# A change to a kernel

A Trainium2 kernel in raw Bass. Each change is traced through the code before it is run; then its result is given, and at the end why.

## The inputs

From the reference program:

~~~python
D_MODEL = 1024
BATCH = 1
SEQ = 1024
DEPTH = 2
N_MIXERS = 3
NORM_EPS = 1e-6
ROPE_THETA = 10000.0
RET_HEADS = 4
RET_QK_DIM = D_MODEL // RET_HEADS
RET_V_DIM = 2 * D_MODEL // RET_HEADS
RET_CHUNK = 128
LRU_WIDTH = -(-(4 * D_MODEL // 3) // 256) * 256
LRU_BLOCKS = 8
LRU_BLOCK_W = LRU_WIDTH // LRU_BLOCKS
LRU_C = 8.0
CONV_WIDTH = 4
SWA_HEAD_DIM = 64
SWA_Q_HEADS = D_MODEL // SWA_HEAD_DIM
SWA_KV_HEADS = 4
SWA_GROUP = SWA_Q_HEADS // SWA_KV_HEADS
SWA_WINDOW = 128
SWA_BLOCK = 128
FFN_HIDDEN = -(-(8 * D_MODEL // 3) // 256) * 256
N_RET = len(range(0, DEPTH, N_MIXERS))
N_LRU = len(range(1, DEPTH, N_MIXERS))
N_SWA = len(range(2, DEPTH, N_MIXERS))
kernel_name = 'hybrid_retention_rglru_swa_sink_decoder'
~~~

The reference program's inputs, by name, type and shape:

~~~text
x: float32 [1, 1024, 1024]
positions: int32 [1, 1024]
mix_norm: float32 [2, 1024]
ffn_norm: float32 [2, 1024]
final_norm: float32 [1024]
ret_w_in: float32 [1, 1024, 6144]
ret_w_out: float32 [1, 2048, 1024]
lru_w_in: float32 [1, 1024, 3072]
lru_conv_w: float32 [1, 4, 1536]
lru_conv_b: float32 [1, 1536]
lru_w_r: float32 [1, 8, 192, 192]
lru_b_r: float32 [1, 8, 192]
lru_w_i: float32 [1, 8, 192, 192]
lru_b_i: float32 [1, 8, 192]
lru_lambda: float32 [1, 1536]
lru_w_out: float32 [1, 1536, 1024]
swa_w_qkv: float32 [0, 1024, 1536]
swa_b_qkv: float32 [0, 1536]
swa_sinks: float32 [0, 16]
swa_w_out: float32 [0, 1024, 1024]
swa_b_out: float32 [0, 1024]
ffn_w_gu: float32 [2, 1024, 5632]
ffn_w_down: float32 [2, 2816, 1024]
~~~

## The kernel

This version passes the check below. Parts that the changes do not touch are left out, as marked.

~~~python
from collections import namedtuple
from contextlib import ExitStack
import concourse.bass as bass
from concourse import mybir
from concourse.alu_op_type import AluOpType as ALU
ACT = mybir.ActivationFunctionType
AX_X = mybir.AxisListType.X
F32 = mybir.dt.float32
F32R = mybir.dt.float32r
I32 = mybir.dt.int32
P = 128
D = 1024
S = 1024
KT = D // P
SB = S // P
# ... lines 16 to 18 left out
DK = D // HEADS
DV = 2 * D // HEADS
# ... lines 21 to 75 left out
RET = -1
FIRST = {RET: NOTHING, 0: counts(0, 0), 1: counts(1, GROUPS_OF_4[0])}
# ... lines 78 to 127 left out
HN_ACT = ([(w, k) for k in FOUR for w in ("Q11h", "q11")] + [(w, k) for k in FOUR for w in ("Q21h", "q21")]
          + [("T1h", 0), ("q12", 0), ("q12", 1), ("T1h", 1), ("T1h", 2), ("q12", 2), ("T1h", 3), ("q12", 3)]
# ... lines 130 to 141 left out
def ht_bank(layer, i):
    return (HT_BANK_RET if layer == RET else HT_BANK)[i]
# ... lines 144 to 148 left out
class Tally:
# ... lines 150 to 153 left out
    def end(self, turns):
        assert self.n - self.start == self.per, (self.n - self.start, self.per)
        self.n = self.start + self.per * turns
# ... lines 157 to 163 left out
def build(nc, x, positions, mix_norm, ffn_norm, final_norm, ret_w_in, ret_w_out, lru_w_in, lru_conv_w,
# ... lines 165 to 167 left out
    with ctx:
# ... lines 169 to 180 left out
        with ExitStack() as one:
            turns_i = sb("turns_i", S, I32, one)
        X = sb("residual", SB * D)
# ... lines 184 to 187 left out
        ssq, rstd, invf, small = sb("ssq", 16), sb("rstd", 8), sb("invf", 1), sb("small", 72)
# ... lines 189 to 197 left out
        t_a, t_b = over(0, "h_sum_a", 4 * 512), over(32, "h_sum_b", 4 * 512)
# ... lines 199 to 202 left out
        cos_t, sin_t = over(0, "cos", S), over(4, "sin", S)
# ... lines 204 to 208 left out
        pos = over(40, "pos", S, I32)
        ang, tmp, rs, rc = (X[:, i * S:(i + 1) * S] for i in (1, 2, 3, 4))
# ... lines 211 to 221 left out
        fn = over(56 + 8 * H_Q11, "final_gain", D)
# ... lines 223 to 225 left out
        T = sb("tmp", 3 * 512)
        dk = sb("square", 640)
        with ExitStack() as one:
            xn = sb("xn", SB * D, F32, one)
# ... lines 230 to 233 left out
        ps = ctx.enter_context(nc.psum_tensor("ps", [P, 8 * BANK], F32))
# ... lines 235 to 246 left out
        def o_and_g(q):
            if ROWS_IN[q] == 0:
                return rows_raw[0][:], rows_raw[1][:]
            at = 4 * D if ROWS_IN[q] == 1 else 0
            return X[:, at:at + 2 * D], X[:, at + 2 * D:at + 4 * D]
# ... lines 252 to 256 left out
        def bank(e, a=0, n=BANK):
# ... lines 258 to 288 left out
        def hn_at(order, what, k, layer):
            if layer == RET and order is HN_ACT:
# ... lines 291 to 294 left out
        def t_cut(k):
            return slice(k * 512, (k + 1) * 512)
# ... lines 297 to 343 left out
        n_sq, n_sq_dve, n_var, n_root, n_rstd = (
            sem("n_sq"), sem("n_sq_dve"), sem("n_var"), sem("n_root"), sem("n_rstd"))
        xn_dve, xn_act, h_rounded = sem("xn_dve"), sem("xn_act"), sem("h_rounded")
        table_arg = sem("table_arg")
        pos_in, mask_in, decay_in, rope_in = sem("pos_in"), sem("mask_in"), sem("decay_in"), sem("rope_in")
# ... lines 349 to 359 left out
        f_summed, f_whi, f_wready = sem("f_summed"), sem("f_whi"), sem("f_wready")
# ... lines 361 to 363 left out
        hn_full, hn_act, hn_dve, hn_pool = sem("hn_full"), sem("hn_act"), sem("hn_dve"), sem("hn_pool")
# ... lines 365 to 377 left out
        def _(sp):
            def x_blocks(first, end):
                for s in range(first, end):
                    sp.dma_start(X[:, s * D:(s + 1) * D], x[0, s * P:(s + 1) * P, :]).then_inc(x_in[s], 16)
# ... lines 382 to 395 left out
            def in_rows(r):
                kind, h, i = IN_ORDER[r]
                a = {"q": h * DK, "k": D + h * DK, "v": 2 * D + h * DV + i * 2 * P,
                     "g": 2 * D + HEADS * DV + h * DV + i * 2 * P}[kind]
# ... lines 400 to 481 left out
            def x_again(half):
                for s in range(4 * half, 4 * half + 4):
                    sp.dma_start(X[:, s * D:(s + 1) * D], x[0, s * P:(s + 1) * P, :]).then_inc(x_back[half], 16)
            def retention():
# ... lines 486 to 495 left out
                sp.dma_start(pos[:], positions.to_broadcast([P, S])).then_inc(pos_in, 16)
                sp.dma_start(invf[:], inv_freq).then_inc(pos_in, 16)
# ... lines 498 to 645 left out
            sp.dma_start(fn[:], final_norm.rearrange("(a n) -> a n", a=1).to_broadcast([P, D]))\
              .then_inc(fn_in, 16)
            for s in range(LAST_BLOCK):
# ... lines 649 to 652 left out
                sp.dma_start(out[0, s * P:(s + 1) * P, :], X[:, s * D:(s + 1) * D]).then_inc(out_done, 16)
            at = LAST_BLOCK * D
            sp.wait_ge(out_dve, len(BY_DVE) + 1)
            sp.dma_start(out[0, LAST_BLOCK * P:S, 0:512], X[:, at:at + 512]).then_inc(out_done, 16)
            sp.wait_ge(out_act, len(BY_ACT) + 1)
            sp.dma_start(out[0, LAST_BLOCK * P:S, 512:D], X[:, at + 512:at + D]).then_inc(out_done, 16)
            sp.wait_ge(out_done, 16 * (SB + 1))
        @block.gpsimd
        def _(pool):
# ... lines 662 to 717 left out
            def first_units(layer):
# ... lines 719 to 725 left out
                def seen(u, p):
                    pool.wait_ge(f_wready, units + AT_FIRST[u, p] + 1)
                def summed(u, p):
                    pool.wait_ge(f_summed, first_sums(n, u, p))
                def sum_1(u):
                    landed(u, 1)
                    landed(u, 2)
                    f_add(f_in_sum(u), raws[u][1], raws[u][2], ALU.add)
                def sum_3(u):
                    landed(u, 0)
                    summed(u, 1)
                    f_add(raws[u][1], raws[u][0], raws[u][1], ALU.subtract)
                def sum_2(u):
                    seen(u, 0)
                    summed(u, 2)
                    f_add(raws[u][0], f_in_sum(u), raws[u][0], ALU.subtract)
                def sum_4(u):
                    seen(u, 4)
                    summed(u, 3)
                    f_add(raws[u][3], raws[u][0], raws[u][3], ALU.subtract)
                if layer == RET:
                    landed(0, 0)
                    lower(0, 0, raws[0][0])
                    landed(1, 0)
                    lower(1, 0, raws[1][0])
                    landed(0, 3)
                    lower(0, 4, raws[0][3])
                    sum_1(0)
                    sum_1(1)
                    landed(1, 3)
                    lower(1, 4, raws[1][3])
                    lower(0, 1, f_in_sum(0))
                    lower(1, 1, f_in_sum(1))
# ... lines 759 to 766 stand in the diff
                    sum_4(0)
                    sum_4(1)
                    lower(0, 5, raws[0][2])
                    summed(0, 6)
                    lower(0, 6, raws[0][3])
                    lower(1, 5, raws[1][2])
                    summed(1, 6)
                    lower(1, 6, raws[1][3])
                    return
                pool.wait_ge(f_wready, units)
                sum_1(0)
                lower(0, 0, raws[0][0])
                sum_3(0)
                lower(1, 0, raws[1][0])
                sum_2(0)
                landed(0, 3)
                lower(0, 4, raws[0][3])
                sum_1(1)
                sum_3(1)
                sum_2(1)
                landed(1, 3)
                lower(1, 4, raws[1][3])
                sum_4(0)
                lower(0, 1, f_in_sum(0))
                lower(1, 1, f_in_sum(1))
                sum_4(1)
                lower(0, 2, raws[0][1])
                lower(1, 2, raws[1][1])
                summed(0, 3)
                lower(0, 3, raws[0][0])
                summed(1, 3)
                lower(1, 3, raws[1][0])
                lower(0, 5, raws[0][2])
# ... lines 800 to 804 left out
            def down_units(n):
# ... lines 806 to 808 left out
                def seen(p, j):
                    pool.wait_ge(f_wready, units + 2 * p + j + 1)
# ... lines 811 to 817 left out
                def sum_t3(j):
                    seen(D_A11, j)
                    pool.wait_ge(f_summed, sums + 2 + j + 1)
                    f_add(f_in_raw(j), f_in_sum(j), f_in_raw(j), ALU.subtract)
                def sum_t4(j):
                    seen(D_A12, j)
# ... lines 824 to 870 left out
            first_units(RET)
# ... lines 872 to 902 left out
            for s in BY_ACT:
                c = slice(s * D, (s + 1) * D)
                pool.wait_ge(n_sq, 56 + s + 1)
                nc.gpsimd.tensor_tensor(X[:, c], X[:, c], fn[:], ALU.mult).then_inc(x_gained, 1)
            c = slice(LAST_BLOCK * D + 512, (LAST_BLOCK + 1) * D)
            pool.wait_ge(f_ev, LAST.ev + 10 + 2 * SB)
            nc.gpsimd.tensor_tensor(r3(0), X[:, c], fn[:, 512:D], ALU.mult).then_inc(x_gained, 1)
        @block.tensor
        def _(pe):
# ... lines 912 to 966 left out
            def norm_and_tile(u0, banks):
                e0 = JB_NORM[2]
                def transposes(i):
# ... lines 970 to 980 left out
                    for s in range(4):
                        c = (NORM_2[q] * 4 + s) * D + k * P
# ... lines 983 to 1003 left out
            def transposes(layer, i):
# ... lines 1005 to 1007 left out
                def left(what, of):
# ... lines 1009 to 1014 left out
                    else:
                        pe.wait_ge(hn_act, hn_at(HN_ACT, "q12", of, layer))
                        pe.wait_ge(hn_dve, hn_at(HN_DVE, "T1", of, layer))
                if layer == RET:
# ... lines 1019 to 1032 left out
                if k == 0:
                    if layer == RET:
# ... lines 1035 to 1038 left out
                    if hf and layer != RET:
# ... lines 1040 to 1069 left out
            def first_products(layer):
                n, which = FIRST[layer], 2 * layer + 1
                def seen(act_of=None, dve_of=None, pool_of=None):
                    if act_of is not None:
                        pe.wait_ge(hn_act, hn_at(HN_ACT, *act_of, layer))
                    if dve_of is not None:
                        pe.wait_ge(hn_dve, hn_at(HN_DVE, *dve_of, layer))
                    if pool_of is not None:
                        pe.wait_ge(hn_pool, hn_at(HN_POOL, *pool_of, layer))
                if layer == RET:
                    product(n, 0, 0, AT_FIRST, lambda k: seen(("Q11h", k), ("Q11l", k)))
                    transposes(layer, 7)
                    seen(("q11", 0))
                    product(n, 1, 0, AT_FIRST)
                    again(n, 0, 4)
                    product(n, 0, 4, AT_FIRST, lambda k: seen(("Q21h", k), ("Q21l", k)))
                    for i in range(8, 12):
                        transposes(layer, i)
                    again(n, 1, 4)
                    product(n, 1, 4, AT_FIRST)
                    for i in range(12, 16):
                        transposes(layer, i)
                else:
                    pe.wait_ge(psum_free, by_halves(which, 1, 4) + 1)
                    seen(("q11", 3), ("Q11l", 3))
                    product(n, 0, 0, AT_FIRST)
                    seen(("q21", 0), ("Q21l", 0))
                    product(n, 1, 0, AT_FIRST)
                    for i in range(8, 12):
                        transposes(layer, i)
                    again(n, 0, 4)
                    seen(("q21", 3), ("Q21l", 3))
                    product(n, 0, 4, AT_FIRST)
                    for i in range(12, 16):
                        transposes(layer, i)
# ... lines 1105 to 1110 stand in the diff
                seen(None, ("Q22l", 1))
                product(n, 1, 2, AT_FIRST)
                seen(None, ("Q22l", 3))
                product(n, 0, 3, AT_FIRST, lambda k: seen(("T2h", k), ("T2l", k)))
                seen(None, ("Q22l", 2))
                product(n, 1, 3, AT_FIRST)
                again(n, 0, 5, True)
                product(n, 0, 5, AT_FIRST, lambda k: seen(("T4h", k), ("T4l", k)))
                again(n, 0, 6, True)
                seen(("Q22h", 2))
                product(n, 0, 6, AT_FIRST)
                for p in (5, 6):
                    again(n, 1, p, True)
                    product(n, 1, p, AT_FIRST)
            def ffn(layer):
                def tile(n, u):
                    for p in range(PRODUCTS):
                        if p < 4:
                            if u < 2:
                                pe.wait_ge(f_ev, n.ev - SB + 4 * u + p + 1)
                            else:
                                tile_read(n, u - 2, p)
                        again(n, u, p)
                        product(n, u, p)
                def down(n, nh, k, s, w, added=None, first=False):
                    if k == 0 and added is not None:
                        pe.wait_ge(f_ev, added)
                    elif k == 0:
                        b = s if w is None else 2 * s + nh
                        tile_read(n, b // 4, b % 4, first)
                    at = k * S + s * P
                    b = (s if w is None else 2 * s + nh) % 8
                    w_h, w_l = f_unit(2 * PRODUCTS + (2 * nh + k if w is None else 2 * k + nh), w is not None)
                    return three(ps[:, b * BANK:(b + 1) * BANK], fa_hi[:, at:at + P], fa_lo[:, at:at + P],
# ... lines 1145 to 1328 left out
            for i in range(7):
                transposes(RET, i)
            pe.wait_ge(cols_ready, 1)
            first_products(RET)
# ... lines 1333 to 1442 left out
        def _(act):
            def full(e):
                act.wait_ge(psum_full, e + 1)
            def square_rows(s, half, into=None):
                c = s * D + half * 512
                into = r3(s) if into is None else into
                nc.scalar.activation(into, X[:, c:c + 512], ACT.Square,
                                     accum_out=ssq[:, half * 8 + s:half * 8 + s + 1]).then_inc(n_sq, 1)
            def load_sqrt():
                nc.scalar.activation(small[:, 71:72], ident[:, 0:1], ACT.Sqrt)
            def root(first, end, turn):
                act.wait_ge(n_var, turn)
                nc.scalar.activation(rstd[:, first:end], ssq[:, first:end],
                                     ACT.Sqrt, bias=eps, scale=1.0 / D).then_inc(n_root, 1)
            def second_norm():
                sq = 24
                (first_a, end_a, turn_a), (first_b, end_b, turn_b) = norm_turns(2)
                def square(s, nh, at):
                    added(act, 2, nh, s)
                    if at >= SB:
                        act.wait_ge(n_sq, sq + s + 1)
                    square_rows(s, nh)
                def scaled(s, half):
                    c = s * D + half * 512
                    nc.scalar.activation(xn[:, c:c + 512], X[:, c:c + 512], ACT.Copy,
# ... lines 1468 to 1475 left out
                for s in range(4):
                    square(s, 0, s)
                for s in range(4, SB):
                    square(s, 1, s)
                for s in range(4, SB):
                    square(s, 0, 4 + s)
# ... lines 1482 to 1486 left out
                for s in range(4):
                    upper(s)
                    square(s, 1, 12 + s)
# ... lines 1490 to 1559 left out
            def norm_by_halves_act(layer, ahead=lambda w: None):
                n, c = 2 * layer + 1, FIRST[layer]
                g0 = C_MIX if layer == RET else C_FFN + layer * 8
                fulls, sq = 16 * (layer + 1), 16 * n - 8
                (_, _, turn_a), (_, _, turn_b) = norm_turns(0 if layer == RET else n)
# ... lines 1565 to 1569 left out
                def from_sum(form, k, src, made):
                    act.wait_ge(hn_dve, hn_at(HN_DVE, made, k, layer))
                    nc.scalar.activation(H_hi[:, h_cut(form, k)], src[:, t_cut(k)], ACT.Copy).then_inc(hn_act, 1)
                def q_12(k):
                    act.wait_ge(hn_dve, hn_at(HN_DVE, "T1", k, layer))
                    from_bank(t_b[:, t_cut(k)], 8 + k)
                def unit(j):
                    act.wait_ge(f_mm, c.mm + j - 3 + 1)
                    w_round_first(c, j)
# ... lines 1579 to 1583 left out
                def scaled(s, half):
                    at = s * D + half * 512
                    nc.scalar.activation(xn_at(half, s), X[:, at:at + 512], ACT.Copy,
# ... lines 1587 to 1592 left out
                        if half:
                            amid(1)
                        scaled(6, half)
                        scaled(7, half)
                if layer == RET:
                    load_sqrt()
                    vectors_in()
                    for s in range(4):
                        act.wait_ge(x_in[s], 16)
                        square_rows(s, 0, junk(s))
                    root(0, 4, turn_a)
                    act.wait_ge(n_rstd, turn_a)
                    for half in range(2):
                        scaled(2, half)
                        scaled(3, half)
                    for j in range(3):
                        w_round_first(c, j)
                    act.wait_ge(cols_ready, 1)
                    act.wait_ge(n_sq, 4)
                    def upper(form, i):
                        from_bank(H_hi[:, h_cut(form, i % 4)], i)
                    def plain(i):
                        act.wait_ge(hn_dve, hn_at(HN_DVE, "Q11l" if i < 4 else "Q21l", i % 4, layer))
                        from_bank(t_q[:, t_cut(i)] if i < 4 else r3(i), i)
                    for k in FOUR:
                        upper(H_Q11, k)
                    plain(0)
                    plain(1)
                    for k in (0, 1, 2):
                        upper(H_Q21, 4 + k)
                    plain(2)
                    plain(3)
                    upper(H_Q21, 7)
                    first_term(c, 0, AT_FIRST)
# ... lines 1627 to 1632 stand in the diff
                            unit(3)
                        else:
                            first_term(c, 1, AT_FIRST)
                            for k in (1, 2, 3):
# ... lines 1637 to 1642 stand in the diff
                    q_12(1)
                    from_sum(H_T1, 1, t_a, "T1")
                else:
                    if layer == 1:
                        for j in range(3):
                            w_round_first(c, j)
                    ahead(31)
                    load_sqrt()
                    for half in range(2):
                        for s in range(4):
                            added(act, n, half, s)
                            if half:
                                act.wait_ge(n_sq, sq + s + 1)
                            square_rows(s, half, junk(s))
                            ahead(32 + s if half == 0 else 37 + s)
                        ahead(36)
                    ahead(41)
                    root(0, 4, turn_a)
                    ahead(48)
                    for k in FOUR:
                        from_bank(H_hi[:, h_cut(H_Q11, k)], k)
                        if k == 0:
                            act.wait_ge(n_sq, sq + 8)
                        from_bank(t_q[:, t_cut(k)], k)
                        ahead(49 + k)
                    for s in range(4, SB):
                        added(act, n, 0, s)
                        square_rows(s, 0, r3(s))
                    ahead(55)
                    for k in FOUR:
                        from_bank(H_hi[:, h_cut(H_Q21, k)], 4 + k)
                        if k == 0:
                            act.wait_ge(n_sq, sq + 12)
                        from_bank(r3(4 + k), 4 + k)
                        ahead(56 + k)
                    ahead(OUT_UNITS)
                    if layer == 0:
                        for j in range(3):
                            w_round_first(c, j)
                    for s in range(4, SB):
                        added(act, n, 1, s)
                        square_rows(s, 1, r3(s - 4))
                    scaled_last()
                    act.wait_ge(n_sq, sq + 16)
                    first_term(c, 0, AT_FIRST)
                    from_sum(H_T1, 0, t_a, "T1")
                    q_12(0)
                    q_12(1)
                    from_sum(H_T1, 1, t_a, "T1")
                    unit(3)
                    first_term(c, 1, AT_FIRST)
                from_sum(H_T1, 2, t_a, "T1")
                q_12(2)
                from_sum(H_T1, 3, t_a, "T1")
# ... lines 1697 to 1711 stand in the diff
                from_sum(H_T2, 2, t_a, "T2")
                from_sum(H_T2, 3, t_a, "T2")
                unit(9)
                for u in range(2):
                    if layer == RET:
                        act.wait_ge(f_mm, AT_FIRST[u, 4] + 1)
                        nc.scalar.activation(in_parts(u)[0], f_bank(u, 0), ACT.Copy).then_inc(r_c11, 1)
                    else:
                        silu_1(c, u, AT_FIRST)
                unit(10)
                for k in FOUR:
                    from_sum(H_T4, k, t_a, "T4")
            def in_first_term(r):
                act.wait_ge(f_mm, PRODUCTS * r + 1)
                act.wait_ge(r_spill[r % 2], 64 * (r // 2))
                nc.scalar.activation(r3(r % 2), in_bank(r, 0), ACT.Copy).then_inc(f_t, 1)
            def in_first_quarter(r):
                act.wait_ge(f_mm, PRODUCTS * r + 5)
                act.wait_ge(r_spill[(r - 1) % 2], 64 * ((r - 1) // 2 + 1))
                nc.scalar.activation(r3(2), in_bank(r, 0), ACT.Silu if IN_ORDER[r][0] == "g" else ACT.Copy)\
                    .then_inc(r_c11, 1)
            def in_silu(r, e, src, out):
                act.wait_ge(f_ev, in_ev(r, e))
                nc.scalar.activation(out, src, ACT.Silu).then_inc(r_sil, 1)
            def turn_table(i, out):
                act.wait_ge(table_arg, i + 1)
                act.wait_ge(hn_dve, hn_at(HN_DVE, "T4l", 3, RET))
                nc.scalar.activation(out[:], (rs, rc)[i], ACT.Sin).then_inc(rope_in, 1)
            def item_rounded(it):
                act.wait_ge(r_qin, 32 * (it + 1))
                if it:
                    act.wait_ge(r_o, 2 * it)
                nc.scalar.activation(iq_hi[:], q_raw[:], ACT.Copy).then_inc(r_qh, 1)
                nc.scalar.activation(ik_hi[:], k_raw[:], ACT.Copy).then_inc(r_qh, 1)
# ... lines 1746 to 1760 left out
            def item_squares(it):
                act.wait_ge(r_ost, 16 * it)
                for blk in range(CHUNK):
                    act.wait_ge(r_o, 2 * it + blk + 1)
                    nc.scalar.activation(o_raw[:, blk * 512:(blk + 1) * 512], bank(4 + blk), ACT.Square,
                                         scale=decayed(it, blk, 1), accum_out=ssq[:, blk:blk + 1]).then_inc(r_osq, 1)
                act.wait_ge(r_osq, 2 * it + 2)
                nc.scalar.activation(rstd[:, 0:CHUNK], ssq[:, 0:CHUNK], ACT.Sqrt, bias=eps, scale=1.0 / DV)\
# ... lines 1769 to 1774 left out
                for blk in range(CHUNK):
                    act.wait_ge(r_ot, 2 * it + blk + 1)
                    nc.scalar.activation(o_raw[:].rearrange("p (d n) -> p d n", d=4)[:, :, blk * P:(blk + 1) * P],
                                         bank(4 + blk).rearrange("p (d n) -> p d n", d=4), ACT.Copy).then_inc(r_oc, 1)
            def rows_upper(q):
                half, h = divmod(q, HEADS)
                act.wait_ge(r_gated, q + 1)
                act.wait_ge(f_mm, PROJECTED + 8 * h + 8 if half else PROJECTED - (0 if h >= 2 else 4))
                nc.scalar.activation(rows_hi[h][:], o_and_g(q)[0], ACT.Copy).then_inc(r_rh, 1)
            def out_round(w):
                if w == 0:
                    act.wait_ge(r_ot, 2 * ITEMS)
                    act.wait_ge(r_rope, 12 * 2 * HEADS)
                elif w == 1:
                    act.wait_ge(r_ost, 16 * ITEMS)
                elif w == 2:
                    act.wait_ge(f_mm, PROJECTED - 1)
                else:
                    act.wait_ge(f_mm, PROJECTED + w - 2)
                act.wait_ge(f_in[w % 8], 16 * (IN_UNITS // 2 + w // 8 + 1))
                nc.scalar.activation(out_ring(w)[0], f_in_raw(w % 8), ACT.Copy).then_inc(f_whi, 1)
            def projected():
                for j in range(11, 17):
                    act.wait_ge(f_mm, j - 2)
                    if j < 14:
                        w_round_first(NOTHING, j)
                    else:
                        tile_round(NOTHING, j)
                for r in range(2, IN_UNITS):
                    kind = IN_ORDER[r][0]
                    for p in range(PRODUCTS):
                        j = PRODUCTS * r + p
                        if p == 0:
                            in_first_term(r)
# ... lines 1809 to 1816 stand in the diff
                        if p == 4 and kind in "vg":
                            in_first_quarter(r)
                        if p == 5 and kind == "g":
                            in_silu(r, E_T6, r3(r % 2), r3(5))
                        if p == 6 and kind == "g":
                            in_silu(r, E_C21, r3(6), r3(4))
                            in_silu(r, E_C12, r3(7), r3(3))
                        if j == FIRST_PART - 1:
                            item_rounded(0)
                        for it, part in PARTS.get(j, ()):
                            if part == 0:
                                item_keys(it)
                            elif part == 1:
                                item_values(it)
                            elif part == 2:
                                item_squares(it)
                            else:
                                item_turned(it)
                            if part == next_rounded(it):
                                item_rounded(it + 1)
                        if j == PROJECTED - 4:
                            rows_upper(0)
                out_round(2)
            def out_ahead(end, done=[3]):
                for w in range(done[0], end):
                    if w in ROWS_AT:
                        rows_upper(ROWS_AT[w])
                    out_round(w)
                done[0] = max(done[0], end)
            def first_chunk(layer, behind):
                n = FIRST[layer]
                for j in (11, 12):
                    multiplied(n, j)
                    w_round_first(n, j)
# ... lines 1851 to 1965 left out
            norm_by_halves_act(RET)
# ... lines 1967 to 2045 left out
            def scaled(s, gained):
                act.wait_ge(n_rstd, norm_turns(4)[s][2])
                act.wait_ge(x_gained, BY_ACT.index(s) + 1 if s in BY_ACT else len(BY_ACT) + 1)
                out_x = X[:, s * D + (512 if s == LAST_BLOCK else 0):(s + 1) * D]
                nc.scalar.activation(out_x, gained, ACT.Copy, scale=rstd[:, s:s + 1]).then_inc(out_act, 1)
            load_sqrt()
            for s, _, turn in norm_turns(4):
# ... lines 2053 to 2055 left out
                nc.scalar.activation(R3[:, s % 4 * D:(s % 4 + 1) * D], X[:, s * D:(s + 1) * D], ACT.Square,
                                     accum_out=ssq[:, s:s + 1]).then_inc(n_sq, 1)
                act.wait_ge(n_sq, 56 + s + 1)
                nc.scalar.activation(rstd[:, s:s + 1], ssq[:, s:s + 1], ACT.Sqrt, bias=eps, scale=1.0 / D)\
                    .then_inc(n_root, 1)
                if s in (3, 5):
                    scaled(s - 2, X[:, (s - 2) * D:(s - 1) * D])
                if s == 6:
                    scaled(5, X[:, 5 * D:6 * D])
            scaled(LAST_BLOCK, r3(0))
        @block.vector
        def _(dve):
            step = Tally(dve_step)
            def link(ins):
                step.up(ins)
                dve.wait_ge(dve_step, step.now())
            def full(e):
                dve.wait_ge(psum_full, e + 1)
            TT, TS, STT = nc.vector.tensor_tensor, nc.vector.tensor_scalar, nc.vector.scalar_tensor_tensor
            def inverse_root(n, first, end, turn):
                if n == 0:
                    dve.wait_ge(n_sq_dve, end)
                dve.wait_ge(n_sq, end if n == 0 else 16 * n - 8 + (2 * end if n % 2 else 12 if first else 16))
                TT(ssq[:, first:end], ssq[:, first:end], ssq[:, 8 + first:8 + end], ALU.add).then_inc(n_var, 1)
                dve.wait_ge(n_root, turn)
                nc.vector.reciprocal(rstd[:, first:end], rstd[:, first:end]).then_inc(n_rstd, 1)
                dve.wait_ge(n_rstd, turn)
            def scaled_2(s, half):
                c = s * D + half * 512
                TS(xn[:, c:c + 512], X[:, c:c + 512], rstd[:, s:s + 1], None, ALU.mult).then_inc(xn_dve, 1)
            def second_norm_begins():
                inverse_root(2, *norm_turns(2)[0])
                for half in range(2):
                    scaled_2(4, half)
                    scaled_2(5, half)
            def second_norm():
                def lower(i):
                    q, k = i // KT, i % KT
                    c = slice(k * S + NORM_2[q] * 512, k * S + (NORM_2[q] + 1) * 512)
                    dve.wait_ge(h_rounded, i + 1)
                    STT(h_lo[:, c], nbank(i), cols[:, C_MIX + 8 + k:C_MIX + 9 + k], h_hi[:, c].bitcast(F32),
                        ALU.mult, ALU.subtract).then_inc(psum_free, 1)
                for i in range(4):
                    lower(i)
                inverse_root(2, *norm_turns(2)[1])
                scaled_2(0, 0)
                scaled_2(1, 0)
                lower(4)
                scaled_2(0, 1)
                scaled_2(1, 1)
# ... lines 2106 to 2147 stand in the diff
                full(e)
                TT(X[:, c], bank(le), X[:, c], ALU.add).then_inc(psum_free, 1)
            def norm_by_halves(layer):
                g0 = C_MIX if layer == RET else C_FFN + layer * 8
                fulls, n = 16 * (layer + 1), 0 if layer == RET else 2 * layer + 1
                (_, _, turn_a), (_, _, turn_b) = norm_turns(n)
                def square(s, half=1):
                    dve.wait_ge(x_in[s], 16)
                    c = s * D + half * 512
                    junk = t_a[:, t_cut(s % 4)] if half else t_b[:, t_cut(s % 4)]
                    STT(junk, X[:, c:c + 512], 1.0, X[:, c:c + 512], ALU.mult, ALU.mult,
                        accum_out=ssq[:, half * 8 + s:half * 8 + s + 1]).then_inc(n_sq_dve if half else n_sq, 1)
                def scaled(half, s):
                    c = s * D + half * 512
                    TS(xn_at(half, s), X[:, c:c + 512], rstd[:, s:s + 1], None, ALU.mult).then_inc(hx_dve, 1)
                def adds(half, nh):
                    for i in range(4):
                        e = by_halves(n, nh, half * 4 + i)
                        if layer == 0:
                            out_add(half, nh, i)
                        else:
                            add(e, i + (4 * nh if half == 0 else 0), half * 4 + i, nh)
                def seen(*what):
                    dve.wait_ge(hn_act, hn_at(HN_ACT, *what, layer))
                def from_bank(out, i, other):
                    k = i % 4 + 4 * (i // 4 % 2)
                    dve.wait_ge(hn_full, fulls + i + 1)
                    b = ht_bank(layer, i)
                    STT(out, ps[:, b * BANK:(b + 1) * BANK], cols[:, g0 + k:g0 + k + 1], other,
                        ALU.mult, ALU.subtract).then_inc(hn_dve, 1)
                def plain(form, k, i, upper):
                    seen(upper, k)
                    c = h_cut(form, k)
                    from_bank(H_lo[:, c], i, H_hi[:, c].bitcast(F32))
                def lower(form, k, src, upper):
                    seen(upper, k)
                    TT(H_lo[:, h_cut(form, k)], src[:, t_cut(k)], H_hi[:, h_cut(form, k)].bitcast(F32),
                       ALU.subtract).then_inc(hn_dve, 1)
                def t_1(k):
                    from_bank(t_a[:, t_cut(k)], 8 + k, t_q[:, t_cut(k)])
                def t_3(k):
                    seen("q12", k)
                    from_bank(t_b[:, t_cut(k)], 12 + k, t_b[:, t_cut(k)])
                def t_4(k):
                    dve.wait_ge(hn_dve, hn_at(HN_DVE, "T2l", k, layer))
                    TT(t_a[:, t_cut(k)], t_a[:, t_cut(k)], r3(4 + k), ALU.subtract).then_inc(hn_dve, 1)
                def t_2(k):
                    dve.wait_ge(hn_dve, hn_at(HN_DVE, "T1l", k, layer))
                    from_bank(t_a[:, t_cut(k)], 12 + k, t_a[:, t_cut(k)])
                if layer == RET:
                    for s in range(4):
                        square(s)
                    inverse_root(n, 0, 4, turn_a)
                    for half in range(2):
                        for s in range(2):
# ... lines 2203 to 2219 stand in the diff
                        adds(0, 0)
                        adds(0, 1)
                    inverse_root(n, 0, 4, turn_a)
                    for half in range(2):
                        for s in range(4):
                            scaled(half, s)
                    adds(1, 0)
                    for k in FOUR:
                        plain(H_Q11, k, k, "q11")
                    for k in (0, 1):
                        plain(H_Q21, k, 4 + k, "q21")
                    adds(1, 1)
                    for k in (2, 3):
                        plain(H_Q21, k, 4 + k, "q21")
                inverse_root(n, 4, SB, turn_b)
                for half in range(2):
                    for s in (4, 5):
                        scaled(half, s)
                if layer == RET:
                    seen("q21", 3)
                for k in FOUR:
                    t_1(k)
                lower(H_T1, 0, t_a, "T1h")
                lower(H_T1, 1, t_a, "T1h")
                t_3(0)
                lower(H_T1, 2, t_a, "T1h")
                lower(H_T1, 3, t_a, "T1h")
                for k in (1, 2, 3):
                    t_3(k)
                for k in (0, 1, 3, 2):
                    t_2(k)
                plain(H_Q22, 0, 12, "Q22h")
                for k in FOUR:
                    lower(H_T3, k, t_b, "T3h")
                plain(H_Q22, 1, 13, "Q22h")
                plain(H_Q22, 3, 15, "Q22h")
                for k in FOUR:
                    lower(H_T2, k, t_a, "T2h")
# ... lines 2258 to 2260 left out
                for k in FOUR:
                    dve.wait_ge(hn_dve, hn_at(HN_DVE, "T4", k, layer))
                    lower(H_T4, k, t_a, "T4h")
# ... lines 2264 to 2275 left out
            def out_add(half, nh, i):
# ... lines 2277 to 2282 left out
                at = (4 * half + i) * D + nh * 512
                TT(X[:, at:at + 512], bank(i + (4 if w == 31 else 0)), X[:, at:at + 512], ALU.add).then_inc(psum_free, 1)
# ... lines 2285 to 2300 left out
            def first_pair_up():
                def less_(u, e):
                    in_less(u, e, AT_FIRST[u, 5 if e == E_C21 else 6] + 1)
                first_sum(RET, 1, E_T5)
                first_sum(RET, 0, E_T7)
                first_sum(RET, 0, E_T6)
                less_(0, E_C21)
                first_sum(RET, 1, E_T7)
                first_sum(RET, 1, E_T6)
# ... lines 2310 to 2312 left out
            def turned(r, first, end):
                at, first_q, c21, c12 = 12 * turned_no(r), in_bank(r, 0), r3(6), r3(7)
                t, o = r3(r % 2), [r3(2 + i) for i in range(4)]
                cs, sn = (cos_t[:, 0:512], cos_t[:, 512:S]), (sin_t[:, 0:512], sin_t[:, 512:S])
# ... lines 2317 to 2366 left out
            def item_outputs(it):
# ... lines 2368 to 2370 left out
                for blk in range(CHUNK):
                    TS(half_of(o_part, blk), bank(4 + blk), decayed(it, blk, 1), rstd[:, blk:blk + 1],
# ... lines 2373 to 2387 left out
            def projected():
                first_pair_up()
                for r in range(2, IN_UNITS):
                    turn = IN_ORDER[r][0] in "qk"
                    for p in range(PRODUCTS):
# ... lines 2393 to 2405 left out
                        turn_arguments(r, p)
# ... lines 2407 to 2580 left out
            def f_add(b, nh, s):
                c = slice(s * D + nh * 512, s * D + (nh + 1) * 512)
                TT(X[:, c], ps[:, b * BANK:(b + 1) * BANK], X[:, c], ALU.add).then_inc(f_ev, 1)
            def lam_min():
                lam = cols[:, C_LAM:C_LAM + 12]
                link(TS(small[:, 24:36], lam, -1.0, None, ALU.mult))
                TT(small[:, 0:12], lam, small[:, 24:36], ALU.min).then_inc(lam_e, 1)
            def lam_log():
                dve.wait_ge(lam_e, 1)
                link(TS(small[:, 24:36], small[:, 24:36], 0.0, None, ALU.max))
                dve.wait_ge(lam_sp, 1)
                z, zz, acc = small[:, 0:12], small[:, 36:48], small[:, 48:60]
                link(TS(z, small[:, 12:24], 2.0, None, ALU.add))
                link(nc.vector.reciprocal(z, z))
                link(TT(z, z, small[:, 12:24], ALU.mult))
                link(TT(zz, z, z, ALU.mult))
                link(TS(acc, zz, 1.0 / 17, 1.0 / 15, ALU.mult, ALU.add))
                for n in (13, 11, 9, 7, 5, 3, 1):
                    link(TT(acc, acc, zz, ALU.mult))
                    link(TS(acc, acc, 1.0 / n, None, ALU.add))
                link(TT(acc, acc, z, ALU.mult))
                link(STT(acc, acc, 2.0, small[:, 24:36], ALU.mult, ALU.add))
                link(TS(cols[:, C_LAM:C_LAM + 12], acc, 4.0, None, ALU.mult))
            norm_by_halves(RET)
# ... lines 2605 to 2613 left out
            def conv(g, base, e0):
                link(take(gc_conv, g))
                for tile in range(GT):
# ... lines 2617 to 2621 left out
                    link(TS(u, ps[:, b:b + S], w(3), w(4), ALU.mult, ALU.add))
                    for back in (1, 2, 3):
                        i = STT(u[:, back:], ps[:, b:b + S - back], w(3 - back), u[:, back:], ALU.mult, ALU.add)
                        if back < 3:
                            link(i)
# ... lines 2627 to 2637 left out
            def gate_chain(g, y_hi, y_lo, meanwhile=lambda nh, blocks: None, early=0):
# ... lines 2639 to 2671 left out
                link(take(gc_gate, g))
                TS(gc_gate[:, 0:3], gc_gate[:, 21:24], -2.0, None, ALU.mult).then_inc(gc_ready, 1)
# ... lines 2674 to 2718 left out
            def final(s):
# ... lines 2720 to 2722 left out
                if s not in BY_ACT:
                    dve.wait_ge(n_rstd, turn)
                    n = 512 if s == LAST_BLOCK else D
                    c = slice(s * D, s * D + n)
                    STT(X[:, c], X[:, c], rstd[:, s:s + 1], fn[:, 0:n], ALU.mult, ALU.mult).then_inc(out_dve, 1)
# ... lines 2728 to 2749 left out
def kernel(**inputs):
# ... lines 2751 to 2759 left out
    y = nc.dram_tensor("out_y", (1, S, D), F32, kind="ExternalOutput").ap()
# ... lines 2761 to 2763 left out
~~~

## The check

Each version is built for the chip and then run in the instruction-level simulator with its race detector on. The run must end, and the outputs must be finite and agree with the reference within bounds. A version can fail by a data race, a semaphore race, a deadlock, NaN or inf, wrong values, a read of memory that it has not written, or a refusal by the build. The simulator fills memory that was never written with NaN and refuses most reads of bytes that still belong to an earlier tile.

## Change 1, to the kernel above

~~~diff
--- before.py
+++ after.py
@@ -759,8 +759,8 @@
                     sum_3(0)
                     sum_3(1)
                     lower(0, 2, raws[0][1])
+                    sum_2(0)
                     lower(1, 2, raws[1][1])
-                    sum_2(0)
                     sum_2(1)
                     lower(0, 3, raws[0][0])
                     lower(1, 3, raws[1][0])
@@ -1105,6 +1105,8 @@
                     again(n, 1, 4)
                     product(n, 1, 4, AT_FIRST)
                 product(n, 0, 1, AT_FIRST, lambda k: seen(("T1h", k), ("T1l", k)))
+                if layer == RET:
+                    seen(("q12", 3))
                 product(n, 1, 1, AT_FIRST)
                 seen(None, ("Q22l", 0))
                 product(n, 0, 2, AT_FIRST, lambda k: seen(("T3h", k), ("T3l", k)))
@@ -1627,6 +1629,8 @@
                     for s in (6, 7):
                         act.wait_ge(x_in[s], 16)
                         square_rows(s, 0, t_b[:, t_cut(s - 4)])
+                    nc.scalar.activation(t_a[:, t_cut(3)], X[:, 7 * D + 512:8 * D], ACT.Square,
+                                         accum_out=ssq[:, 15:16]).then_inc(n_sq_dve, 1)
                     plain(4)
                     def between(half):
                         if half == 0:
@@ -1637,6 +1641,7 @@
                                 plain(4 + k)
                     scaled_last(between)
                     unit(4)
+                    unit(5)
                     act.wait_ge(n_sq, SB)
                     from_sum(H_T1, 0, t_a, "T1")
                     q_12(0)
@@ -1697,15 +1702,19 @@
                 if layer != RET:
                     unit(4)
                 q_12(3)
-                unit(5)
+                if layer != RET:
+                    unit(5)
+                else:
+                    unit(6)
                 for k in FOUR:
                     from_sum(H_T3, k, t_b, "T3")
                 fourth(0)
-                unit(6)
+                unit(7 if layer == RET else 6)
                 fourth(1)
                 fourth(3)
                 fourth(2)
-                unit(7)
+                if layer != RET:
+                    unit(7)
                 from_sum(H_T2, 0, t_a, "T2")
                 from_sum(H_T2, 1, t_a, "T2")
                 unit(8)
@@ -1809,8 +1818,10 @@
                         if j + 3 < PROJECTED:
                             act.wait_ge(f_mm, j + 1)
                             tile_round(NOTHING, j + 3)
-                        if r == 3 and p in (2, 3):
-                            turn_table(p - 2, (sin_t, cos_t)[p - 2])
+                        if (r, p) == (3, 6):
+                            turn_table(0, sin_t)
+                        elif (r, p) == (4, 0):
+                            turn_table(1, cos_t)
                         if j == PROJECTED - 3:
                             out_round(0)
                             out_round(1)
@@ -2106,42 +2117,34 @@
                 for i in range(5, 2 * KT):
                     lower(i)
             parts = (6.28125, 0.00193500518798828125, 3.01991598196e-07)
-            def angles():
-                dve.wait_ge(pos_in, 32)
-                link(nc.vector.tensor_copy(tmp, pos[:]))
-                link(TS(ang, tmp, invf[:], None, ALU.mult))
-            def turns(unit):
-                link(TS(tmp, ang, 1.0 / (6.283185307179586 * unit), None, ALU.mult))
-                link(nc.vector.tensor_copy(turns_i[:], tmp))
-            def whole_turns():
-                link(nc.vector.tensor_copy(tmp, turns_i[:]))
             def less(i, unit):
                 link(STT(ang, tmp, -parts[i] * unit, ang, ALU.mult, ALU.add))
-            def turn_arguments(r, p):
-                if (r, p) == (2, 0):
-                    angles()
-                elif (r, p) == (2, 1):
-                    turns(4096.0)
-                elif (r, p) == (2, 2):
-                    whole_turns()
-                    less(0, 4096.0)
-                elif (r, p) == (2, 3):
-                    less(1, 4096.0)
-                    less(2, 4096.0)
-                elif (r, p) == (2, 4):
-                    turns(1.0)
-                elif (r, p) == (2, 5):
-                    whole_turns()
-                    less(0, 1.0)
-                elif (r, p) == (2, 6):
-                    less(1, 1.0)
-                    less(2, 1.0)
-                elif (r, p) == (3, 0):
+            def turn_argument(i):
+                if i == 0:
+                    dve.wait_ge(pos_in, 32)
+                    link(nc.vector.tensor_copy(tmp, pos[:]))
+                elif i == 1:
+                    link(TS(ang, tmp, invf[:], None, ALU.mult))
+                elif i in (2, 8):
+                    link(TS(tmp, ang, 1.0 / (6.283185307179586 * (4096.0 if i == 2 else 1.0)), None, ALU.mult))
+                elif i in (3, 9):
+                    link(nc.vector.tensor_copy(turns_i[:], tmp))
+                elif i in (4, 10):
+                    link(nc.vector.tensor_copy(tmp, turns_i[:]))
+                elif i < 14:
+                    less((i - 5) % 6, 4096.0 if i < 8 else 1.0)
+                elif i == 14:
                     TS(rs, ang, 3.1415925, -3.1415925, ALU.min, ALU.max).then_inc(table_arg, 1)
-                elif (r, p) == (3, 1):
+                elif i == 15:
                     dve.wait_ge(table_arg, 1)
                     link(STT(rc, rs, -1.0, rs, ALU.mult, ALU.max))
+                elif i == 16:
                     TS(rc, rc, -1.0, 1.5707963267948966, ALU.mult, ALU.add).then_inc(table_arg, 1)
+            def turn_arguments(r, p):
+                if r in (2, 3):
+                    first = 9 * (r - 2) + (0, 2, 3, 4, 5, 7, 8)[p]
+                    for i in range(first, first + (2 if p in (0, 4) else 1)):
+                        turn_argument(i)
             link(nc.vector.memset(eps, EPS))
             def add(e, le, s, nh):
                 c = slice(s * D + nh * 512, s * D + (nh + 1) * 512)
@@ -2203,17 +2206,16 @@
                             scaled(half, s)
                     dve.wait_ge(vec_T, 1)
                     nc.vector.tensor_copy(cols[:], ps[:, 0:P]).then_inc(cols_ready, 1)
-                    square(4)
-                    square(4, 0)
                     dve.wait_ge(cols_ready, 1)
                     for k in FOUR:
                         plain(H_Q11, k, k, "Q11h")
+                    square(4)
+                    square(4, 0)
                     for k in (0, 1, 2):
                         plain(H_Q21, k, 4 + k, "Q21h")
                     square(5)
                     square(5, 0)
                     square(6)
-                    square(7)
                     plain(H_Q21, 3, 7, "Q21h")
                 else:
                     if layer == 1:
~~~

### Trace

1. Hunks in order.
 - Pool, `first_units`, RET: `sum_2(0)` moves ahead of `lower(1, 2, ...)`. It touches `raws[0][0]`, `f_in_sum(0)`, `f_summed`, `f_wready`.
 - PE: for RET, `seen(("q12", 3))` is added before `product(n, 1, 1, AT_FIRST)`, on `hn_act`.
 - ACT: a new Square of block 7, columns 512 to 1023, goes to `t_a` cut 3 with accumulator `ssq[:, 15:16]`, incrementing `n_sq_dve`.
 - ACT: `unit(5)` moves ahead of the first T1 rounding; `unit(6)` moves ahead of T3; `unit(7)` moves ahead of `fourth(1)`.
 - ACT: the sin table moves from (3,2) to (3,6), and the cos table from (3,3) to (4,0).
 - DVE: the turn arguments are respread over r = 2 and 3.
 - DVE: `square(4)` and `square(4, 0)` move behind four `plain(H_Q11)`; `square(7)` is removed.

2. Pool. The sum order stays 1(0), 1(1), 3(0), 3(1), 2(0), 2(1), and the lowers keep their own order, so neither `f_summed` nor `f_wready` changes meaning. Does `sum_2(0)` overwrite `raws[0][0]` too soon? `seen(u, 0)` requires the first weight tile to be ready, and `summed(u, 2)` carries the sum order. The other reader, `sum_3(0)`, is earlier on the same engine, and `summed(0, 2)` waits for its increment. Neither wait needs `lower(1, 2)`, so no cycle arises.

3. The removed `square(7)` carried `dve.wait_ge(x_in[7], 16)`, the write of `t_a` cut 3, `ssq[15]` and one `n_sq_dve`. On ACT, the loop `for s in (6, 7): act.wait_ge(x_in[s], 16)` precedes the new instruction, so its input has landed. X, `t_a` and `ssq` are F32 in SBUF, and the accumulator form is the one `square_rows` uses, so the operands are legal.

4. `n_sq_dve` now has two producers. Can the first wait, 4, be met by the ACT increment? DVE waits `n_sq_dve >= 4`, then issues the TT that increments `n_var`. ACT passes `root(0, 4, turn_a)` only after that `n_var`, and the new Square is later still. The first wait therefore sees exactly squares 0 to 3. The second is `end` = 8: four, plus squares 4, 5, 6, plus ACT, is 8, and every one is required.

5. Scratch. `t_a` cut 3 was last junk for DVE `square(3)`, which is complete before `n_var`. Its next writer is `t_1(3)`, behind `inverse_root(n, 4, SB, turn_b)` and its wait for 8. `ssq[12:16]` is read only by that second TT. The neighbouring ACT squares use `t_b` cuts 2 and 3 and `ssq[6:8]`, and share no byte.

6. Moved `square(4)`. `n_sq` totals four from ACT, two from DVE (blocks 4 and 5), two from ACT (6 and 7), which is 8. ACT's `wait_ge(n_sq, 4)` stays unambiguous, because DVE had already waited for 4 before adding anything. `plain(H_Q11, k)` waits on Q11h, and ACT issues all four before it needs a DVE square. `act.wait_ge(n_sq, SB)` still precedes `q_12(0)`, which overwrites `t_b` cut 0. The `hn_dve` order is untouched.

7. `unit(5)` waits `f_mm >= 3` with `c.mm` = 0 (`NOTHING`, taken as zero). The third product is (0,4). It wants Q21h, already issued by ACT, and Q21l 3, which follows squares 4 to 6 on DVE. Those squares wait only for `x_in`. `again(n, 0, 4)` is left out; the bank-0 term of unit 0 is evacuated by `first_term(c, 0)`, which precedes. Transposes 8 to 11 come after this product on PE, and nothing printed in it needs T1 or q12. No cycle appears.

8. What order did the old `unit(5)` supply? It stood after `q_12(3)`, so product (1,1), consuming weight tile 5, could not overwrite a PSUM bank that `q_12(3)` still read. The Trainium skill's PSUM page makes TensorE against ScalarE on one bank and quadrant a collision. That implied order is gone, and `seen(("q12", 3))` now states it. `q_12(3)` itself waits for T1 3, so DVE's read of the same transposed data is covered too. T1h 3 is demanded by product (0,1). Tile 4 keeps its ACT place, so product (0,1) loses nothing.

9. `unit(6)` needs four products. Product (1,4) follows transposes 8 to 11, which `q_12(3)` already required, plus `first_term(c, 1)` and tile 3, both earlier. `unit(7)` needs five. Product (0,1) wants T1h and T1l. DVE passes `t_3(0)` once q12 0 and transpose 12 are there, then makes T1l 2 and 3. Transposes 12 and 15 wait for q12 and T1 marks, 13 and 14 for q11 and Q11l marks, all ahead of `unit(7)`. Nothing needs `fourth(1)`.

10. Could (0,2) or (1,2) now overtake `fourth`? Before (0,2) stands `seen(None, ("Q22l", 0))`, and before (1,2) `("Q22l", 1)`. Each Q22l waits for its Q22h, and the later pair waits for Q22l 3 and 2. These are explicit and do not lean on the unit order. ACT rounds 3, 4, 5, 6, 7, 8 in order for RET, each once; the else branches keep the other layers' order. `unit` does not enter the `hn_act` list.

11. Turn arguments. For r = 2 the groups are 0,1 | 2 | 3 | 4 | 5,6 | 7 | 8. For r = 3 they are 9,10 | 11 | 12 | 13 | 14,15 | 16 | 17, and 17 matches no branch. Indices 5, 6, 7 give parts 0, 1, 2 with 4096. Indices 11, 12, 13 give `(i - 5) % 6` = 0, 1, 2 with 1.0. Index 8 is caught by `(2, 8)` first. The arithmetic sequence is the old one; linked instructions number 15 before and after, so `dve_step` is consistent. `rs` at 14 is followed by the wait on `table_arg` 1 at 15, and 15 is linked before 16.

12. Tables. ACT at (3,6) needs `table_arg` 1, made at DVE (3,4); at (4,0) it needs 2, made at (3,5). Is a table needed sooner? `in_first_term(4)` waits `r_spill[0] >= 128`, the spill of units 0 and 2, ahead of the cos table. If unit 2 were "q" or "k", its rotation would need cos and ACT would hang. `IN_ORDER` and the line calling `turned` are left out, so this is not decided. For unit 3 ACT's first demand is `in_first_term(5)`, after (4,0), if DVE's own placement allows.

13. Lifetimes. `rs` and `rc` are X blocks 3 and 4, now read until (3,6) and (4,0). The calls that reload X lie in left-out lines; q and k items depend on rotated data, hence on both tables. `cos_t` and `sin_t` are written later than before and keep the T4l 3 wait.

14. Weighing. No printed line yields a fault. The riskiest new access is product (1,1) against `q_12(3)`, closed by `seen(("q12", 3))`; next is the shared `n_sq_dve`, closed by the `n_var` chain. What remains open is a hang over the later cos table, resting on unseen unit order. The forecast is that the version should pass.

Verdict before the run: it passes the check (chance of passing: 83 in 100).

### Result

The version passed the check. It also gave the right result on a Trainium2 chip.

## Why change 1 passed

A near version failed with a data race:

~~~text
PsumBankConflict: PSUM bank conflict (core 0): PE WRITE(ps) and the earlier Activation READ(ps) both use PSUM bank 5, partitions 0-31, and nothing orders them: the earlier instruction is Activation instruction #57 and engine PE is only synchronized with Activation instructions through #56.
Prior Instruction I-13160 : ACT Activation wait:S[hn_full]>=12 out=[dt.float32@h_sum_b_set+1536:[[2048, 128], [1, 512]]] in=[dt.float32@ps_set+2560:[[4096, 128], [1, 512]], 0, dt.float32@cols_set+3:[[128, 128], [1, 1]], 0] func=ActivationFunctionType.Copy  update:S[hn_act]++1
[cut]
~~~

From that version to this one:

~~~diff
--- before.py
+++ after.py
@@ -1106,4 +1106,6 @@
                     product(n, 1, 4, AT_FIRST)
                 product(n, 0, 1, AT_FIRST, lambda k: seen(("T1h", k), ("T1l", k)))
+                if layer == RET:
+                    seen(("q12", 3))
                 product(n, 1, 1, AT_FIRST)
                 seen(None, ("Q22l", 0))
~~~

The weakest point is PSUM bank 5 between `q_12(3)` and `product(n, 1, 1, AT_FIRST)`. Before the change, `unit(5)` stood after `q_12(3)` on ACT. The product consumes weight tile 5, so waiting for that tile also ordered PE behind the read. The change rounds tile 5 before the first T1 rounding, and that implied order is lost. `seen(("q12", 3))`, a wait on `hn_act`, now states it.

The near version differs only by lacking that wait. Its message names an ACT read with `S[hn_full]>=12`, source `ps_set+2560` (5 × 512, bank 5) and output `h_sum_b_set+1536` (`t_b` cut 3), which is `q_12(3)`. PE was synchronized only through Activation instruction #56, and the read is #57. The message does not name the PE write, but the code and the repair place it in `product(n, 1, 1, AT_FIRST)`: the added wait stands directly before that product, and the next product follows `seen(None, ("Q22l", 0))`, whose Q22h ACT makes only after `q_12(3)`. `product(n, 0, 1, ...)` waits for T1h 3, issued just before `q_12(3)`, one mark short.

The deciding rule is in the message, which demands an order between the PE write and the ACT read of one bank. The Trainium skill's PSUM page agrees: TensorE and ScalarE on one bank and quadrant at once raise `PSUM_COLLISION`. This version also ran correctly on the chip; the near version on a chip is not run.

The trace in hindsight. The forecast was right. Step 8 decided it: it named the order that the old place of `unit(5)` supplied and the new line that replaces it. One wording is loose: step 2, "The other reader, sum_3(0)", leaves unsaid that `lower(0, 0, raws[0][0])` on Pool also reads that buffer; the `seen(0, 0)` that the step names waits for tile 0 and covers it. Step 5's "read only by that second TT" holds for this norm; later norms refill and read `ssq`. Recounted and correct: `n_sq_dve` 4 + 3 + 1 = 8, `n_sq` 8, 15 linked instructions, and `f_mm` waits 3, 4 and 5. Step 7 took `NOTHING` as zero; steps 9, 10, 12 and 13 lean on left-out lines. The pass settles the hang doubt of step 12 and, for these runs, the X block lifetimes of step 13.

To carry over. When a rounding or other producer step is moved earlier on one engine, list the PSUM reads it used to follow, and check that the consumer on TensorE waits explicitly for the last of them before writing that bank.
